# A change to a kernel

A Trainium2 kernel in raw Bass for eight cores. Each change is traced through the code before it is run; then its result is given, and at the end why.

## The inputs

From the reference program:

~~~python
D_MODEL = 1024
BATCH = 32
SEQ = 256
DEPTH = 1
DEC_BATCH = 8
DEC_SEQ = 4096
PAST_LEN = 512
GRID_W = 64
D_RNN = 1024
RNN_HEADS = 16
RNN_HEAD_DIM = D_RNN // RNN_HEADS
CONV_W = 4
CONV_LEFT = 2
LRU_C = 8.0
D_GMLP = 1024
GMLP_GROUPS = 8
GMLP_GROUP_DIM = D_GMLP // GMLP_GROUPS
CHUNK = 128
D_FF = 2816
N_MOD = 9
EPS = 1e-6
IN_COLS = 2 * D_RNN + 2 * D_GMLP + 2 * D_MODEL
IN_SPLITS = (D_RNN, 2 * D_RNN, 2 * D_RNN + D_GMLP, 2 * D_RNN + 2 * D_GMLP,
             2 * D_RNN + 2 * D_GMLP + D_MODEL)
kernel_name = "hybrid_rglru_gmlp_diffusion_step"
def setup_inputs(seed: int = 0) -> dict:
    key = jax.random.key(seed)
    ks = jax.random.split(key, 40)
    nrm = lambda k, shape, s: jax.random.normal(k, shape, jnp.float32) * s
    gain = lambda k, shape: 1.0 + 0.02 * jax.random.normal(k, shape, jnp.float32)
    L = DEPTH
    a0 = jax.random.uniform(ks[18], (L, 2, D_RNN), jnp.float32, 0.9, 0.999)
    return {
        "x_prompt": nrm(ks[0], (BATCH, SEQ, D_MODEL), 1.0),
        "x_sample": nrm(ks[1], (DEC_BATCH, DEC_SEQ, D_MODEL), 1.0),
        "state_rnn_fwd": nrm(ks[2], (DEC_BATCH, DEPTH, D_RNN), 1.0),
        "state_rnn_bwd": nrm(ks[3], (DEC_BATCH, DEPTH, D_RNN), 1.0),
        "c": nrm(ks[4], (DEC_BATCH, D_MODEL), 1.0),
        "c_ctx": nrm(ks[5], (D_MODEL,), 1.0),
        "w_mod": nrm(ks[6], (L, D_MODEL, N_MOD * D_MODEL), D_MODEL ** -0.5),
        "b_mod": nrm(ks[7], (L, N_MOD * D_MODEL), 0.02),
        "norm1": gain(ks[8], (L, D_MODEL)),
        "norm2": gain(ks[9], (L, D_MODEL)),
        "norm3": gain(ks[10], (L, D_MODEL)),
        "ff1_gate": nrm(ks[11], (L, D_MODEL, D_FF), D_MODEL ** -0.5),
        "ff1_up": nrm(ks[12], (L, D_MODEL, D_FF), D_MODEL ** -0.5),
        "ff1_down": nrm(ks[13], (L, D_FF, D_MODEL), D_FF ** -0.5),
        "w_in": nrm(ks[14], (L, D_MODEL, IN_COLS), D_MODEL ** -0.5),
        "conv_w": nrm(ks[15], (L, CONV_W, D_RNN), CONV_W ** -0.5),
        "conv_b": nrm(ks[16], (L, D_RNN), 0.02),
        "w_r": nrm(ks[17], (L, 2, RNN_HEADS, RNN_HEAD_DIM, RNN_HEAD_DIM), RNN_HEAD_DIM ** -0.5),
        "b_r": nrm(ks[19], (L, 2, D_RNN), 0.02),
        "w_i": nrm(ks[20], (L, 2, RNN_HEADS, RNN_HEAD_DIM, RNN_HEAD_DIM), RNN_HEAD_DIM ** -0.5),
        "b_i": nrm(ks[21], (L, 2, D_RNN), 0.02),
        "lam": jnp.log(a0 / (1.0 - a0)),
        "gmlp_norm": gain(ks[22], (L, D_GMLP)),
        "w_s": nrm(ks[23], (L, GMLP_GROUPS, CHUNK, CHUNK), CHUNK ** -0.5),
        "b_s": gain(ks[24], (L, GMLP_GROUPS, CHUNK)),
        "w_br": nrm(ks[25], (L, D_RNN, D_MODEL), D_RNN ** -0.5),
        "w_bg": nrm(ks[26], (L, D_GMLP, D_MODEL), D_GMLP ** -0.5),
        "w_out": nrm(ks[27], (L, D_MODEL, D_MODEL), D_MODEL ** -0.5),
        "ff2_gate": nrm(ks[28], (L, D_MODEL, D_FF), D_MODEL ** -0.5),
        "ff2_up": nrm(ks[29], (L, D_MODEL, D_FF), D_MODEL ** -0.5),
        "ff2_down": nrm(ks[30], (L, D_FF, D_MODEL), D_FF ** -0.5),
        "norm_f": gain(ks[31], (D_MODEL,)),
    }
~~~

## The kernel

This version passes the check below. Parts that the changes do not touch are left out, as marked.

~~~python
import contextlib
import math
import numpy as np
import concourse.bass as bass
import concourse.mybir as mybir
from concourse.bass_utils import run_bass_kernel_spmd
F32 = mybir.dt.float32
BF16 = mybir.dt.bfloat16
I32 = mybir.dt.int32
AF = mybir.ActivationFunctionType
ALU = mybir.AluOpType
D = 1024
DFF = 2816
NJ = DFF // 128
NT = 10
EPS = 1e-6
# ... lines 17 to 22 stand in the diff
    def __init__(self, vb, f):
        self.vb = vb
        self.f = f
    def get(self):
        return self.f(self.vb.b)
class VB:
# ... lines 29 to 33 left out
def res(x):
    return x.get() if isinstance(x, Lazy) else x
class Prog:
    ENG = ("pe", "act", "dve", "pool", "sp")
    def __init__(self):
        self.ops = []
# ... lines 40 to 43 left out
        self.first = False
        self.groups = {}
    def add(self, eng, emit, reads=(), writes=(), dma=False, dur=0.1, tbl=None, cost=0.0, vbs=()):
        i = len(self.ops)
        deps = set()
        lw = self.last_w
        rd = self.readers
        for k in reads:
# ... lines 52 to 57 stand in the diff
                deps.add(j)
            r = rd.get(k)
            if r:
                deps.update(r)
        deps.discard(i)
        for k in reads:
            r = rd.get(k)
            if r is None:
                r = rd[k] = []
            r.append(i)
        for k in writes:
            lw[k] = i
            rd[k] = []
        for v in vbs:
            v.left += 1
        g = self.grp if eng == "act" and tbl is not None else None
        if g is not None:
            n = self.groups.setdefault(g, [0, 0])
            n[1] += 1
            if self.first:
# ... lines 78 to 84 stand in the diff
        left = [0] * n
        for i, op in enumerate(ops):
            left[i] = len(op["deps"])
            for d in op["deps"]:
                succ[d].append(i)
        ready = {e: [] for e in self.ENG}
        rt = [0.0] * n
# ... lines 92 to 103 left out
        def at(e, i):
# ... lines 105 to 122 left out
        while len(order) < n:
# ... lines 124 to 141 left out
            t0, e = best
# ... lines 143 to 161 left out
            dur = op["dur"]
# ... lines 163 to 171 left out
            for v in opens(op):
                banks.sort()
                _, v.b, prev = banks.pop(0)
                if prev is not None:
                    op["deps"].update(prev.users)
            end = t0 + dur
            free[e] = end
            if op["dma"]:
                st = max(end, dma_free)
                dma_free = st + op["cost"]
                end = dma_free + dma_lat
            for v in op["vbs"]:
                v.left -= 1
                v.users.append(i)
                if v.left == 0:
                    banks.append((end + lat, v.b, v))
            order.append(i)
# ... lines 189 to 196 stand in the diff
            newpos[i] = p
        out = []
        for i in order:
            op = ops[i]
            op["deps"] = {newpos[d] for d in op["deps"]}
            out.append(op)
        self.ops = out
        self.end = max(free.values())
    def build(self, nc, stack, dma_ring):
        ops = self.ops
        n_dma = {e: 0 for e in self.ENG}
        dma_ops = {e: [] for e in self.ENG}
        for i, op in enumerate(ops):
            if op["dma"]:
# ... lines 211 to 221 left out
        for i, op in enumerate(ops):
# ... lines 223 to 225 left out
            for d in sorted(op["deps"], reverse=True):
# ... lines 227 to 237 left out
                waits.append(d)
# ... lines 239 to 266 left out
        def run(engname, eng):
            for i, op in enumerate(ops):
                if op["eng"] != engname:
                    continue
                for d in op["waits"]:
                    sem, val, _ = ops[d]["sig"]
                    eng.wait_ge(sem, val)
# ... lines 274 to 277 left out
            if engname in dsem:
                n = n_dma[engname]
                K = dma_ring[engname]
                for j in range(min(n, K)):
                    last_n = ((n - 1 - j) // K) * K + j
                    eng.wait_ge(dsem[engname][j], 16 * (last_n // K + 1))
# ... lines 284 to 298 left out
def build_nc():
    nc = bass.Bass("TRN2", target_bir_lowering=False)
    P = Prog()
    def din(name, shape):
        return nc.dram_tensor(name, list(shape), F32, kind="ExternalInput").ap()
    def dout(name, shape):
        return nc.dram_tensor(name, list(shape), F32, kind="ExternalOutput").ap()
    def dscr(name, shape, dt):
        return nc.dram_tensor(name, list(shape), dt, kind="Internal").ap()
    xin = din("xin", [NT, 128, 4096])
    vecs = din("vecs", [128, 256])
    gvb_d = din("gvb", [128, D])
    bs_d = din("bs", [1, D])
# ... lines 312 to 316 left out
    PIECES = {"mod": (18, 4096), "gu1": (11, 4096), "wd1": (8, 2816), "wx": (2, 4096), "wg": (2, 4096),
              "wv": (2, 4096), "wu": (2, 4096), "f1": (4, 4096), "f2": (4, 4096), "wo": (2, 4096),
              "gu2": (11, 4096), "wd2": (8, 2816)}
    WSRC = {k: din("w_" + k, [n, 128, m]) for k, (n, m) in PIECES.items()}
    WSCR = {k: dscr("s_" + k, [n, 128, m], BF16) for k, (n, m) in PIECES.items() if k != "mod"}
# ... lines 322 to 328 left out
    with contextlib.ExitStack() as top:
        INFO = {}
        cur = [16640]
        def al(name, shape, dt, at=None):
            n = int(np.prod(shape[1:])) * (2 if dt == BF16 else 4)
            off = cur[0] if at is None else at
            if at is None:
                cur[0] += (n + GR - 1) // GR * GR
            h = nc.alloc_sbuf_tensor_at(name, list(shape), dt, offset=off)
            INFO[h[:].name] = (off, 2 if dt == BF16 else 4)
            return h
        PS = top.enter_context(nc.psum_tensor("PS", [128, 8, 512], F32))
        psname = PS[:].name
        def keys(ap):
            if isinstance(ap, Lazy):
                return [("vb", ap.vb.i)]
            st = ap.ap
            row = st[0][0]
            lo = hi = ap.offset % row
# ... lines 348 to 355 left out
        def ks(*aps):
            out = []
            for a in aps:
                if a is not None and not isinstance(a, (int, float)):
                    out.extend(keys(a))
            return out
        def vbs(*aps):
            return tuple({a.vb.i: a.vb for a in aps if isinstance(a, Lazy)}.values())
        def cols(ap):
            ap = ap.f(0) if isinstance(ap, Lazy) else ap
            n = 1
            for _, m in ap.ap[1:]:
                n *= m
            return n
# ... lines 370 to 373 left out
        def bank(v):
            return Lazy(v, lambda b: PS[:, b, :])
        def bankc(v, lo, hi):
            return Lazy(v, lambda b: PS[:, b, lo:hi])
        def mm(out, pairs, rd, start=True, stop=True, claim=(), before=None):
            def emit(e):
                n = len(pairs)
                ins = None
                o = res(out)
                for i, (l, rh) in enumerate(pairs):
                    ins = e.matmul(o, lhsT=l, rhs=rh, start=(start and i == 0), stop=(stop and i == n - 1))
                return ins
            P.add("pe", emit, ks(*rd) + ([("vo", before.i)] if before else []), ks(out, *claim) + [("vo", out.vb.i)], dur=len(pairs) * max(0.064, 0.000421 * cols(out)), vbs=vbs(out))
        TSET = {AF.Silu: 1, AF.Tanh: 3, AF.Gelu_apprx_tanh: 2, AF.Exp: 4, AF.Ln: 4, AF.Square: 7, AF.Copy: 7, AF.Identity: 7,
                AF.Sigmoid: 8, AF.Sin: 1}
        def act(out, in_, func, bias=None, scale=None, accum=None, claim=()):
            def emit(e):
                kw = {}
                if bias is not None:
                    kw["bias"] = bias
                if scale is not None:
                    kw["scale"] = scale
                if accum is not None:
                    kw["accum_out"] = accum
                return e.activation(out=out, in_=res(in_), func=func, **kw)
            P.add("act", emit, ks(in_, bias, scale), ks(out, accum, *claim), dur=0.17 + 0.00085 * cols(out) + (0.1 if bias is not None else 0.0),
                  tbl=TSET[func], vbs=vbs(in_))
        def tt(eng, out, in0, in1, op):
            P.add(eng, lambda e: e.tensor_tensor(out=out, in0=res(in0), in1=res(in1), op=op), ks(in0, in1), ks(out),
# ... lines 403 to 418 stand in the diff
        def dcost(ap, scale):
            sz = 2 if ap.dtype == BF16 else 4
            n = 1
            for _, m in ap.ap:
                n *= m
            return n * sz * scale / DMABW
        def ld(eng, out, in_, r=(), cast=False):
            P.add(eng, lambda e: e.dma_start(out=out, in_=in_), list(r), ks(out), dma=True, dur=ISSUE[eng],
                  cost=dcost(out, 2.6 if cast else 1.0))
        def st(eng, out, in_, w=()):
            P.add(eng, lambda e: e.dma_start(out=out, in_=in_), ks(in_), list(w), dma=True, dur=ISSUE[eng], cost=dcost(in_, 1.0))
        XG = [al("XG%d" % i, [128, 8, 512], F32) for i in range(2)]
        XM = al("XM", [128, 8, 512], BF16)
        HM = al("HM", [128, 8, 512], BF16)
        YG = al("YG", [128, 8, 512], BF16)
        ZB = al("ZB", [128, 8, 512], BF16)
        SQ = al("SQ", [128, 8, 512], BF16)
        NW = 4
        WR = [al("WR%d" % i, [128, 4096], BF16) for i in range(NW)]
        off = lambda t: INFO[t[:].name][0]
        hoff = [cur[0], cur[0] + NJ * 1024]
# ... lines 440 to 442 left out
        UT = [al("UT%d" % i, [128, 512], F32, at=hoff[0] + 8192 + 2048 * i) for i in range(4)]
        soff = cur[0]
        cur[0] = soff + 25344
        class Pool:
            def __init__(self, tag, spec):
                self.r = {}
                for nm, (n, cols, dt, at) in spec.items():
                    sz = cols * (2 if dt == BF16 else 4)
                    self.r[nm] = [al("%s%s%d" % (tag, nm, i), [128, cols], dt, at=at + sz * i) for i in range(n)]
                self.i = {nm: 0 for nm in spec}
            def get(self, nm):
                i = self.i[nm]
                self.i[nm] = i + 1
                return self.r[nm][i % len(self.r[nm])]
# ... lines 457 to 475 stand in the diff
        NTMP = 4
        TMP = [al("TMP%d" % i, [128, 512], F32) for i in range(NTMP)]
        BD = al("BD", [128, 2, 2, 8, 128], BF16)
        GVB = al("GVB", [128, D], F32)
        WST = al("WST", [128, 8, 128], BF16)
        BSH = al("BSH", [2, 8, 128], BF16)
# ... lines 482 to 499 left out
        XRC = al("XRC", [128, 8, 4], F32)
# ... lines 501 to 503 left out
        SB2 = al("SB2", [128, 8, 2], BF16)
        tcnt = [0]
        def temp():
            t = TMP[tcnt[0] % NTMP]
            tcnt[0] += 1
            return t
        def cond(t):
            return 0 if t < 8 else 1
        def sh_ap(c_, k, m):
            return MOD[:, c_, 3 * k * 8 + m:3 * k * 8 + m + 1]
# ... lines 514 to 536 stand in the diff
                        for kc in range(8):
                            ins = e.matmul(PS[:, b.b, (4 * h + m) * 2:(4 * h + m) * 2 + 2],
# ... lines 539 to 545 stand in the diff
                k = i // 3
                if i % 3 == 1:
                    stt(NS[:, c_, k, :], MOD[:, c_, 8 * i:8 * i + 8], 1.0, VT[:, R_N1 + 8 * k:R_N1 + 8 * k + 8], ALU.add, ALU.mult)
                elif i % 3 == 2:
                    ts("dve", GH[:, c_, k, :], MOD[:, c_, 8 * i:8 * i + 8], 0.5, None, ALU.mult)
        def norm_sq(xg, hh):
            act(SQ[:, 4 * hh:4 * hh + 4, :], xg[:, 4 * hh:4 * hh + 4, :], AF.Square)
        def norm_mm():
            b = nb()
            mm(bank(b), [(ONES[:], SQ[:, m, :]) for m in range(8)], [SQ[:], ONES[:]])
            return b
        def norm_rs(b, rs):
            act(rs[:], bank(b), AF.Ln, bias=EPSC[:, 0:1], scale=1.0 / D)
            act(rs[:], rs[:], AF.Exp, scale=-0.5)
# ... lines 560 to 573 left out
        def ff_gu(which, tiles, first):
            hold = {}
            def step(j):
# ... lines 577 to 580 left out
                for (xm, h) in tiles:
# ... lines 582 to 584 left out
                    sg = temp()
                    for (b, a) in ((bg, 0), (bu, 1)):
                        mm(bank(b), [(wv[:, a, kc, jj * 128:(jj + 1) * 128], xm[:, kc, :]) for kc in range(8)], [w[:], xm[:]],
                           claim=(sg[:],) if a == 0 else (), before=bg if a == 1 else None)
# ... lines 589 to 610 left out
        def wx_keys(i):
            return [("W", "wx", i, q) for q in range(4)]
        def wx_slice(pl, c, first):
            sl = pl.get("WX")
            i, q = c // 4, c % 4
            src = slice(q * 1024, (q + 1) * 1024)
            if first:
                ld("pool", sl[:], WSRC["wx"][i][:, src], cast=True)
                st("sp", WSCR["wx"][i][:, src], sl[:], [("W", "wx", i, q)])
            else:
                ld("sp", sl[:], WSCR["wx"][i][:, src], [("W", "wx", i, q)])
# ... lines 622 to 654 stand in the diff
            xc, xcb = xcv
            dc = 8 * d + c
            th = pl.get("TH")
            ti = pl.get("TI")
            spans = [(0, 512)] + ([(512, 513)] if W > 512 else [])
            for lo, hi in spans:
                for kind, dst, hb in ((0, th, HBR), (1, ti, HBI)):
                    b = nb()
                    mm(bankc(b, 0, hi - lo), [(BD[:, d, kind, c, :], xcb[:, s0 + lo:s0 + hi])],
                       [BD[:, d, kind, c, :], xcb[:, s0 + lo:s0 + hi]])
                    act(dst[:, lo:hi], bankc(b, 0, hi - lo), AF.Tanh, bias=hb[:, dc:dc + 1], scale=0.5)
            jobs[(p, c, d)] = dict(th=th, ti=ti, W=W, xc=xc[:, s0:s0 + W], dc=dc)
        def ix(j):
            W = j["W"]
            stt(j["ti"][:, 0:W], j["ti"][:, 0:W], 1.0, j["xc"], ALU.add, ALU.mult)
        def ex1(pl, j, g):
            W, dc = j["W"], j["dc"]
            A = j["th"][:, 0:W]
            j["bb"] = pl.get("BB")
            P.grp, P.first = g, True
            act(A, A, AF.Exp, bias=L4[:, dc:dc + 1], scale=L4[:, dc:dc + 1], claim=(j["bb"][:, 0:W],))
            P.grp, P.first = None, False
            j["g"] = g
            stt(j["bb"][:, 0:W], A, 0.99999994, A, ALU.min, ALU.mult)
        def ex2(j):
            B = j["bb"][:, 0:j["W"]]
# ... lines 681 to 683 left out
        def ex3(j):
            B = j["bb"][:, 0:j["W"]]
# ... lines 686 to 688 left out
        def bx(j):
            W = j["W"]
# ... lines 691 to 694 left out
        def scan_f(p, c, j):
            bb, A, W, h = j["bb"], j["th"], j["W"], j["ti"]
# ... lines 697 to 707 left out
        def scan_b(p, c, j):
            bb, A, h = j["bb"], j["th"], j["ti"]
# ... lines 710 to 719 left out
        def yr(c, jb, hf, g):
            bb = jb["ti"][:, 0:512]
            tt("dve", bb, bb, hf, ALU.add)
            tt("dve", g[:, c, :], g[:, c, :], bb, ALU.mult)
        clock = [0.0]
        def weave(main, sides):
# ... lines 726 to 728 left out
            t0 = clock[0]
# ... lines 730 to 743 left out
        tk8 = lambda t: t[:].rearrange("p a b -> p (a b)")
        def ld_x(t, xg):
            ld("sp", tk8(xg), xin[t])
# ... lines 747 to 773 left out
        def gr_steps(Ts, first):
            held = {}
            def step(T, c):
# ... lines 777 to 781 left out
                hm = T["hm"]
# ... lines 783 to 785 left out
        def v_steps(Ts, first):
            held = {}
            def step(T, n):
                if "w" not in held:
                    held["w"] = [piece("wv", 0, first), piece("wv", 1, first)]
                hm, vn = T["hm"], T["vn"]
# ... lines 792 to 808 left out
        def u_steps(Ts, first):
# ... lines 810 to 812 left out
            def um(T, g):
# ... lines 814 to 819 left out
                hm = T["hm"]
# ... lines 821 to 823 left out
            def mix(T, g):
                b = nb()
                vn = T["vn"]
                def emit(e):
# ... lines 828 to 844 left out
        def f_steps(loop, Ts, first):
            held = {}
            kind = "f1" if loop == 1 else "f2"
            def step(T, f):
# ... lines 849 to 851 left out
                hm, m2 = T["hm"], T["m2"]
# ... lines 853 to 858 left out
                src = T["yg"] if loop == 1 else T["gg"]
# ... lines 860 to 863 left out
                else:
                    m1 = temp()
                    stt(m1[:], ta[:], 1.0, bank(bo), ALU.add, ALU.mult)
                    tt("dve", T["yg"][:, f, :], m1[:], m2[:, f, :], ALU.add)
            return [(3.5, lambda T=T, f=f: step(T, f)) for f in range(8) for T in Ts]
        def out_steps(Ts, first):
            held = {}
            def step(T, m):
                if m % 4 == 0 and m not in held:
                    held[m] = held[m + 1] = held[m + 2] = held[m + 3] = piece("wo", m // 4, first)
                w = held[m]
                xg = T["xg"]
                o = (m % 4) * 1024
                b = nb()
                mg = T["yg"]
                mm(bank(b), [(w[:, o + kc * 128:o + (kc + 1) * 128], mg[:, kc, :]) for kc in range(8)], [w[:], mg[:]])
                stt(xg[:, m, :], bank(b), GH[:, cond(T["t"]), 1, m:m + 1], xg[:, m, :], ALU.mult, ALU.add)
# ... lines 881 to 887 stand in the diff
        memset("dve", LNH[:], math.log(0.5))
        memset("dve", EPSC[:], EPS)
        for c_ in range(2):
            act(SB2[:, :, c_], VT[:, 8 * c_:8 * c_ + 8], AF.Silu)
        sg_ = TMP[0][:, 0:16]
        act(sg_, VT[:, R_LAM:R_LAM + 16], AF.Sigmoid)
        act(LL[:], sg_, AF.Ln)
# ... lines 895 to 916 stand in the diff
        P.add("pool", lambda e: e.iota(RI[:], [[1, 64]], base=0, channel_multiplier=0), (), ks(RI[:]))
        cp("dve", QF, QI[:])
        cp("dve", RV, RI[:])
        act(FR, QF, AF.Exp, scale=-math.log(10000.0) / 256.0)
        for q2 in range(2):
            ts("dve", ANG[:, q2, :], RV, FR[:, q2:q2 + 1], None, ALU.mult)
        ts("dve", ANG[:, 2:4, :], ANG[:, 0:2, :], math.pi / 2, None, ALU.add)
        ts("dve", TQ, ANG, 1.0 / (2 * math.pi), 0.5, ALU.mult, ALU.add)
        cp("dve", KI[:], TQ)
        cp("dve", KF, KI[:])
        tt("dve", CM, KF, TQ, ALU.is_gt)
        tt("dve", KF, KF, CM, ALU.subtract)
        stt(ANG, KF, -2 * math.pi, ANG, ALU.mult, ALU.add)
        ts("dve", ANG, ANG, 3.14159, -3.14159, ALU.min, ALU.max)
        act(TAB[:], ANG, AF.Sin)
        for m in range(8):
            norm_apply(8, XG[0], 0, RS[0], XM, m)
# ... lines 934 to 939 stand in the diff
            lob = al("BSLO", [1, D], BF16, at=INFO[lo[:].name][0])
            tt("dve", lob[:], GVB[0:1, :], hi, ALU.subtract)
            st("sp", BSHS[0:1, :], hi, ["BSHS0"])
            st("sp", BSHS[1:2, :], lob[:], ["BSHS1"])
        def consts():
            ld("sp", BSH[:].rearrange("o g p -> o (g p)"), BSHS[:, :], ["BSHS0", "BSHS1"])
            ld("sp", GVB[:], gvb_d[:, :])
            ld("pool", WST[:].rearrange("p g q -> p (g q)"), wst_d[:, :])
            for d in range(2):
# ... lines 949 to 962 stand in the diff
            norm_apply(8, XG[0], 1, RS[0], HM, m)
        st_xa("sp", 8, XG[0])
# ... lines 965 to 1002 stand in the diff
            norm_rs(norm_mm(), RS[1])
# ... lines 1004 to 1018 stand in the diff
        ld_xa(8, XG[1])
        main = f_steps(2, Ts, True) + out_steps(Ts, True)
        sides = [(56.5, lambda: ld_xa(9, XG[0])), (56.6, lambda: ld("sp", tk8(XM), XM3[2], [("XM3", 2)]))]
        sides += [(72, lambda: st("pool", XB[0], tk8(XG[1]), [("XB", 0)]))]
        weave(main, sides)
        def n1_sides(t, xg, tl):
            r = [(tl, lambda: ld_x(t, xg))]
            for m in range(8):
                r.append((50 + 1.4 * m, lambda m=m: pos_add(t, xg, m)))
            r += norm_sides(t, 0, xg, RS[0], XM, 62, 66, 70, 77, 2.2)
            return r
        for A in range(8):
            xg = XG[A % 2]
            xo = XG[1 - A % 2]
            p = A - 1
            main = ff_gu(1, [(XM, H[0])], False) + ff_d(1, [(A, xg, H[0])], False)
# ... lines 1035 to 1041 stand in the diff
                sides = norm_sides(p, 1, xo, RS[1], HM, None, 0.1, 5, 6, 1.4)
                sides += [(0.2, lambda p=p, xo=xo: st_xa("pool", p, xo)), (18, lambda p=p: st_hm(p, HM))]
                held = {}
                def fconv(p, c, held):
                    if c % 4 == 0:
                        slot = held["w"] = WR[wcnt[0] % NW]
                        wcnt[0] += 1
                        ld("sp", slot[:], WSCR["wx"][c // 4], wx_keys(c // 4))
                    conv(PF, p, c, HM, held["w"], (c % 4) * 1024, J)
                    a, n, s0 = win(p)
                    st("pool", XCS[c][:, a:a + n], J[(p, c)][0][:, s0:s0 + n], [("XC", c, p)])
                def fscan(p, c):
                    j = J[(p, c, 0)]
# ... lines 1055 to 1057 left out
                    st("pool", HFS[c][:, a:a + n], j["ti"][:, s0:s0 + n], [("HF", c, p)])
                def fe1(p, c):
                    j = J[(p, c, 0)]
                    ex1(PF, j, (p, GF(p, c), 0 if (p, c, 1) not in J else 1))
                    ex2(j)
                    ex3(j)
                for c in range(8):
                    t0 = 19 + 5.6 * c
                    sides += [(t0, lambda p=p, c=c, held=held: fconv(p, c, held)),
# ... lines 1067 to 1072 stand in the diff
                sides += [(30, lambda: ld("sp", tk8(YG), XM3[1], [("XM3", 1)])), (60, lambda: ld("sp", tk8(XG[0]), XB[0], [("XB", 0)])),
                          (77, lambda: ld("sp", tk8(XM), XM3[0], [("XM3", 0)]))]
            sides.append((100, lambda xg=xg: norm_sq(xg, 0)))
            weave(main, sides)
        T7 = TC(7, 0, HM, YG, ZB, XG[0])
        T6 = TC(6, 0, HM, YG, ZB, XG[1])
        Ts = {t: TC(t, 0, HM, YG, ZB, XG[(7 - t) % 2]) for t in range(8)}
        T7, T6 = Ts[7], Ts[6]
        main = (ff_gu(2, [(XM, H[0]), (YG, H[1])], True) + ff_d(2, [(8, XG[0], H[0]), (9, XG[1], H[1])], True)
                + v_steps([T7], False) + u_steps([T7], False) + f_steps(1, [T7], False) + f_steps(2, [T7], False)
                + out_steps([T7], False) + v_steps([T6], False) + u_steps([T6], False) + gr_steps([T6], False))
        sides = norm_sides(7, 1, XG[1], RS[1], HM, None, 0.1, 7, 8, 1.4)
        sides += [(0.2, lambda: st_xa("sp", 7, XG[1])), (30, lambda: ld("sp", tk8(XG[1]), XB[1], [("XB", 1)]))]
# ... lines 1086 to 1110 left out
        for c in range(8):
            t0 = 36 + 22 * c
# ... lines 1113 to 1123 left out
        def b_ldxc(p, c):
            xc = PF.get("XC")
# ... lines 1126 to 1137 left out
        def b_gate(p, c):
            xc, xcb = J[(p, c)]
# ... lines 1140 to 1151 left out
        for A in range(7, -1, -1):
# ... lines 1153 to 1155 left out
            if A >= 1:
                B = A - 1
                T = Ts[B]
                main += f_steps(1, [T], False) + f_steps(2, [T], False) + out_steps([T], False)
                for c in range(8):
                    t0 = 6 + 8.3 * c
                    sides += [(t0 - 10, lambda B=B, c=c: b_ldxc(B, c)), (t0, lambda B=B, c=c: b_gate(B, c)),
                              (t0 + 7.5, lambda B=B, c=c: ix(J[(B, c, 1)])),
                              (74 + 4.5 * c, lambda B=B, c=c: b_ldhf(B, c)),
                              (77 + 4.5 * c, lambda B=B, c=c: b_e1(B, c)), (82.5 + 4.5 * c, lambda B=B, c=c: b_scan(B, c))]
                sides.append((40, lambda B=B, T=T: ld_xa(B, T["xg"])))
                sides += norm_sides(B, 2, T["xg"], RS[1], XM, 178, 186, 190, 193, 2.2)
                if A >= 2:
                    C = A - 2
# ... lines 1170 to 1176 stand in the diff
    f = lambda a: np.ascontiguousarray(np.asarray(a, dtype=np.float32))
    x_prompt, x_sample = f(inputs["x_prompt"]), f(inputs["x_sample"])
    c, c_ctx = f(inputs["c"]), f(inputs["c_ctx"])
    sf, sbw = f(inputs["state_rnn_fwd"]), f(inputs["state_rnn_bwd"])
    g = lambda n: f(inputs[n])[0]
    def kn(w):
# ... lines 1183 to 1218 left out
    for kind, nm in enumerate(("w_r", "w_i")):
# ... lines 1220 to 1250 left out
def kernel(**inputs):
    maps = make_in_maps(inputs)
    nc = build_nc()
    res = run_bass_kernel_spmd(nc, maps, core_ids=list(range(8)))
# ... lines 1255 to 1266 left out
~~~

## The check

Each version is built for the chip and then run in the instruction-level simulator with its race detector on. The run must end, and the outputs must be finite and agree with the reference within bounds. A version can fail by a data race, a semaphore race, a deadlock, NaN or inf, wrong values, a read of memory that it has not written, or a refusal by the build. The simulator fills memory that was never written with NaN and refuses most reads of bytes that still belong to an earlier tile.

## Change 1, to the kernel above

~~~diff
--- before.py
+++ after.py
@@ -17,6 +17,7 @@
 GR = 32
 DMABW = 270000.0
 SWITCH_BIAS = 6.0
+PE_LAT = 0.15
 R_C0, R_C1, R_BMOD, R_N1, R_N2, R_N3, R_NF = 0, 8, 16, 88, 96, 104, 112
 R_CW, R_CB, R_BR, R_BI, R_LAM, R_SF, R_SB = 128, 160, 168, 184, 200, 216, 224
 class Lazy:
@@ -52,6 +53,10 @@
             j = lw.get(k)
             if j is not None:
                 deps.add(j)
+            if type(k) is tuple and k[0] == "vb":
+                for j in rd.get(k, ()):
+                    if self.ops[j]["eng"] != eng:
+                        deps.add(j)
         for k in writes:
             j = lw.get(k)
             if j is not None:
@@ -78,7 +83,7 @@
                 n[0] += 1
         self.ops.append(dict(eng=eng, emit=emit, dma=dma, deps=deps, dur=dur, tbl=tbl, cost=cost, vbs=vbs, t=self.now, i=i,
                              grp=g, first=g is not None and self.first))
-    def schedule(self, nbanks, lat, dma_lat, switch, bias):
+    def schedule(self, nbanks, lat, pe_lat, dma_lat, switch, bias):
         ops = self.ops
         n = len(ops)
         succ = [[] for _ in range(n)]
@@ -189,8 +194,9 @@
             op["sim"] = (t0, end)
             for j in succ[i]:
                 left[j] -= 1
-                if rt[j] < end + lat:
-                    rt[j] = end + lat
+                w = end + (pe_lat if ops[j]["eng"] == "pe" and op["eng"] != "pe" else lat)
+                if rt[j] < w:
+                    rt[j] = w
                 if left[j] == 0:
                     unlock(j)
         for p, i in enumerate(order):
@@ -403,16 +409,16 @@
                   dur=0.15 + 0.00104 * cols(out), vbs=vbs(in0, in1))
         def ts(eng, out, in0, s1, s2, op0, op1=None):
             if op1 is None:
-                P.add(eng, lambda e: e.tensor_scalar(out=out, in0=in0, scalar1=s1, scalar2=None, op0=op0), ks(in0, s1), ks(out),
-                      dur=0.15 + 0.0008 * cols(out))
+                P.add(eng, lambda e: e.tensor_scalar(out=out, in0=res(in0), scalar1=s1, scalar2=None, op0=op0), ks(in0, s1), ks(out),
+                      dur=0.15 + 0.0008 * cols(out), vbs=vbs(in0))
             else:
-                P.add(eng, lambda e: e.tensor_scalar(out=out, in0=in0, scalar1=s1, scalar2=s2, op0=op0, op1=op1),
-                      ks(in0, s1, s2), ks(out), dur=0.15 + 0.0008 * cols(out))
+                P.add(eng, lambda e: e.tensor_scalar(out=out, in0=res(in0), scalar1=s1, scalar2=s2, op0=op0, op1=op1),
+                      ks(in0, s1, s2), ks(out), dur=0.15 + 0.0008 * cols(out), vbs=vbs(in0))
         def stt(out, in0, scalar, in1, op0, op1):
             P.add("dve", lambda e: e.scalar_tensor_tensor(out=out, in0=res(in0), scalar=scalar, in1=res(in1), op0=op0, op1=op1),
                   ks(in0, scalar, in1), ks(out), dur=0.18 + 0.0011 * cols(out), vbs=vbs(in0, in1))
         def cp(eng, out, in_):
-            P.add(eng, lambda e: e.tensor_copy(out=out, in_=in_), ks(in_), ks(out), dur=0.12 + 0.0005 * cols(out))
+            P.add(eng, lambda e: e.tensor_copy(out=out, in_=res(in_)), ks(in_), ks(out), dur=0.12 + 0.0005 * cols(out), vbs=vbs(in_))
         def memset(eng, ap, val):
             P.add(eng, lambda e: e.memset(ap, val), (), ks(ap), dur=0.1 + 0.0005 * cols(ap))
         ISSUE = {"sp": 0.08, "act": 0.08, "pool": 0.9}
@@ -457,19 +463,17 @@
         o = hoff[1]
         PF = Pool("F", {"TH": (8, 520, F32, o), "TI": (8, 520, F32, o + 16640), "BB": (3, 520, F32, o + 33280),
                         "XC": (3, 520, F32, o + 39520), "XCB": (2, 528, BF16, o + 45760), "HF": (3, 512, F32, o + 39520)})
-        PF.r["XR"] = PF.r["BB"]
-        PF.i["XR"] = 0
         assert o + 47872 <= cur[0]
         sq = off(SQ)
         PD = Pool("D", {"TH": (4, 520, F32, soff), "TI": (4, 520, F32, soff + 8320), "BB": (3, 520, F32, soff + 16640),
                         "XC": (2, 520, F32, sq), "XCB": (2, 528, BF16, sq + 4160), "WX": (1, 1024, BF16, soff + 22912)})
-        PD.r["XR"] = PD.r["BB"]
-        PD.i["XR"] = 0
         x0, x1 = off(XG[0]), off(XG[1])
         PC = Pool("C", {"TH": (4, 520, F32, soff), "TI": (4, 520, F32, soff + 8320), "BB": (4, 520, F32, soff + 16640),
-                        "XC": (4, 520, F32, x1), "XCB": (4, 528, BF16, x1 + 8320), "XR": (2, 520, F32, x0 + 8192),
-                        "WX": (1, 1024, BF16, x1 + 12544)})
-        PC.r["WX"].append(al("CWX1", [128, 1024], BF16, at=x0 + 12416))
+                        "XC": (3, 520, F32, x0 + 8192), "XCB": (1, 528, BF16, x0 + 14432), "WX": (3, 1024, BF16, hoff[1] + 16384)})
+        PC.r["XC"].append(al("CXC3", [128, 520], F32, at=hoff[0] + 16384))
+        PC.r["WX"].append(al("CWX3", [128, 1024], BF16, at=hoff[0] + 18464))
+        PC.r["XCB"].append(al("CXCB1", [128, 528], BF16, at=hoff[0] + 20512))
+        PC.r["XCB"] += [al("CXCB%d" % (2 + i), [128, 528], BF16, at=x1 + 1056 * i) for i in range(2)]
         G9 = al("G9", [128, 8, 512], BF16, at=x0)
         XGT = al("XGT", [128, 8, 512], F32, at=soff)
         RS = [al("RS%d" % i, [128, 512], F32) for i in range(2)]
@@ -514,23 +518,45 @@
         def vt(r):
             return VT[:, r:r + 1]
         wcnt = [0]
+        STQ = []
+        stc = [0]
         def piece(kind, idx, first=False):
             slot = WR[wcnt[0] % NW]
             wcnt[0] += 1
             n = PIECES[kind][1]
-            if first:
+            if first and STQ:
+                for q in range(2):
+                    z = slice(q * n // 2, (q + 1) * n // 2)
+                    sg = STQ[stc[0] % len(STQ)]
+                    stc[0] += 1
+                    ld("sp", sg[:, 0:n // 2], WSRC[kind][idx][:, z])
+                    cp("dve", slot[:, z], sg[:, 0:n // 2])
+                if kind != "mod":
+                    st("pool", WSCR[kind][idx], slot[:, 0:n], [("W", kind, idx)])
+            elif first:
                 ld("pool", slot[:, 0:n], WSRC[kind][idx], cast=True)
                 if kind != "mod":
                     st("sp", WSCR[kind][idx], slot[:, 0:n], [("W", kind, idx)])
             else:
                 ld("sp", slot[:, 0:n], WSCR[kind][idx], [("W", kind, idx)])
             return slot
-        def precast(kind, idx):
-            P.add("pool", lambda e: e.dma_start(out=WSCR[kind][idx], in_=WSRC[kind][idx]), [], [("W", kind, idx)], dma=True)
-        def mod_group(i):
+        def mod_group(i, slots=None, stage=None):
             b = nb()
             for h in range(2):
-                w = piece("mod", 2 * i + h, True)
+                if slots is None:
+                    w = piece("mod", 2 * i + h, True)
+                else:
+                    w = slots[h]
+                    if stage is None:
+                        ld("pool", w[:], WSRC["mod"][2 * i + h], cast=True)
+                    else:
+                        ld("sp", stage[h][:], WSRC["mod"][2 * i + h])
+                        for q in range(2):
+                            z = slice(2048 * q, 2048 * q + 2048)
+                            if q == 0:
+                                cp("dve", w[:, z], stage[h][:, z])
+                            else:
+                                act(w[:, z], stage[h][:, z], AF.Copy)
                 def emit(e, w=w, h=h):
                     ins = None
                     for m in range(4):
@@ -539,7 +565,7 @@
                                            lhsT=w[:, kc * 512 + m * 128:kc * 512 + (m + 1) * 128], rhs=SB2[:, kc, :],
                                            start=(kc == 0), stop=(kc == 7))
                     return ins
-                P.add("pe", emit, ks(w[:], SB2[:]), ks(bank(b)), dur=2.1, vbs=(b,))
+                P.add("pe", emit, ks(w[:], SB2[:]), ks(bank(b)), dur=1.1, vbs=(b,))
             for c_ in range(2):
                 pv = Lazy(b, lambda q, c_=c_: PS[:, q, 0:16].rearrange("p (r c) -> p r c", c=2)[:, :, c_])
                 tt("dve", MOD[:, c_, 8 * i:8 * i + 8], pv, VT[:, R_BMOD + 8 * i:R_BMOD + 8 * i + 8], ALU.add)
@@ -622,33 +648,31 @@
             return sl, 0
         def conv(pl, p, c, hm, w, o, jobs):
             b = nb()
-            mm(bank(b), [(w[:, o + kc * 128:o + (kc + 1) * 128], hm[:, kc, :]) for kc in range(8)], [w[:, o:o + 1024], hm[:]])
-            xr = pl.get("XR")
             xc = pl.get("XC")
             xcb = pl.get("XCB")
+            mm(bank(b), [(w[:, o + kc * 128:o + (kc + 1) * 128], hm[:, kc, :]) for kc in range(8)], [w[:, o:o + 1024], hm[:]],
+               claim=(xc[:, 0:512],))
             W = width(p)
+            tap = lambda k: vt(R_CW + 8 * k + c)
             if p < 8:
-                if p == 0:
-                    memset("dve", xr[:, 0:3], 0.0)
-                else:
-                    cp("dve", xr[:, 0:3], XRC[:, c, 0:3])
-                act(xr[:, 3:515], bank(b), AF.Copy)
+                act(xc[:, 0:512], bank(b), AF.Identity, bias=vt(R_CB + c), scale=tap(3))
+                if p == 7:
+                    ts("dve", xc[:, 512:513], bankc(b, 511, 512), tap(2), vt(R_CB + c), ALU.mult, ALU.add)
+                for k in (2, 1, 0):
+                    n0 = 3 - k
+                    stt(xc[:, n0:512], bankc(b, 0, 512 - n0), tap(k), xc[:, n0:512], ALU.mult, ALU.add)
+                    if p == 7 and k < 2:
+                        stt(xc[:, 512:513], bankc(b, 510 + k - 1, 510 + k), tap(k), xc[:, 512:513], ALU.mult, ALU.add)
+                    if p > 0:
+                        stt(xc[:, 0:n0], XRC[:, c, k:3], tap(k), xc[:, 0:n0], ALU.mult, ALU.add)
                 if p < 7:
-                    act(XRC[:, c, 0:3], bankc(b, 509, 512), AF.Copy)
-                else:
-                    memset("dve", xr[:, 515:516], 0.0)
-                src = [xr[:, k:k + W] for k in range(4)]
-                dst = xc[:, 0:W]
+                    cp("dve", XRC[:, c, 0:3], bankc(b, 509, 512))
             else:
-                x3 = xr[:, 0:518].rearrange("p (s l) -> p s l", l=259)
-                memset("dve", x3[:, :, 0:2], 0.0)
-                memset("dve", x3[:, :, 258:259], 0.0)
-                act(x3[:, :, 2:258], Lazy(b, lambda q: PS[:, q, :].rearrange("p (s l) -> p s l", l=256)), AF.Copy)
-                src = [x3[:, :, k:k + 256] for k in range(4)]
-                dst = xc[:, 0:512].rearrange("p (s l) -> p s l", l=256)
-            ts("dve", dst, src[0], vt(R_CW + c), vt(R_CB + c), ALU.mult, ALU.add)
-            for k in range(1, 4):
-                stt(dst, src[k], vt(R_CW + 8 * k + c), dst, ALU.mult, ALU.add)
+                act(xc[:, 0:512], bank(b), AF.Identity, bias=vt(R_CB + c), scale=tap(2))
+                x3 = xc[:, 0:512].rearrange("p (s l) -> p s l", l=256)
+                for k, lo, hi in ((1, 1, 256), (0, 2, 256), (3, 0, 255)):
+                    stt(x3[:, :, lo:hi], Lazy(b, lambda q, k=k, lo=lo, hi=hi: PS[:, q, :].rearrange("p (s l) -> p s l", l=256)[:, :, lo + k - 2:hi + k - 2]),
+                        tap(k), x3[:, :, lo:hi], ALU.mult, ALU.add)
             act(xcb[:, 0:W], xc[:, 0:W], AF.Copy)
             jobs[(p, c)] = (xc, xcb)
         def gate(pl, p, c, d, xcv, jobs, s0=0, W=512):
@@ -881,7 +905,6 @@
             return [(1.75, lambda T=T, m=m: step(T, m)) for T in Ts for m in range(8)]
         ld("sp", VT[:], vecs[:, :])
         ld_x(8, XG[0])
-        ld("sp", GVB[0:1, :], bs_d[:, :])
         memset("dve", ONES[:], 1.0)
         memset("dve", NEGH[:], -0.5)
         memset("dve", ONEC[:], 1.0)
@@ -895,22 +918,26 @@
         ts("dve", L4[:], LL[:], 4.0, None, ALU.mult)
         ts("dve", HBR[:], VT[:, R_BR:R_BR + 16], 0.5, None, ALU.mult)
         ts("dve", HBI[:], VT[:, R_BI:R_BI + 16], 0.5, None, ALU.mult)
-        mod_group(0)
-        mod_group(1)
-        ld("pool", tk8(XG[1]), xin[9])
+        STG = [al("STG%d" % i, [128, 4096], F32, at=hoff[0] + 16384 * i) for i in range(4)]
+        MS = [al("MS%d" % i, [128, 4096], BF16, at=off(t)) for i, t in enumerate((XM, YG, HM, ZB))]
+        mod_group(0, MS[0:2], STG[0:2])
+        mod_group(1, MS[2:4], STG[2:4])
+        for nm, at in (("0", off(BD)), ("1", off(GVB)), ("2", soff + 16384), ("3", off(HM))):
+            STQ.append(al("STQ" + nm, [128, 2048], F32, at=at))
+        ld_x(9, XG[1])
         for i in range(2):
             norm_sq(XG[i], 0)
             norm_sq(XG[i], 1)
             norm_rs(norm_mm(), RS[i])
-        QI = al("QI", [128, 2], I32, at=hoff[0])
-        SCR = al("SCR", [128, 2048], F32, at=hoff[0] + 4096)
+        QI = al("QI", [128, 2], I32, at=off(WST))
+        SCR = al("SCR", [128, 1280], F32, at=off(BD))
         QF = SCR[:, 0:2]
         FR = SCR[:, 32:34]
-        RI = al("RI", [128, 64], I32, at=hoff[0] + 128)
+        RI = al("RI", [128, 64], I32, at=off(WST) + 128)
         RV = SCR[:, 64:128]
         ANG = SCR[:, 256:512].rearrange("p (a b) -> p a b", b=64)
         TQ = SCR[:, 512:768].rearrange("p (a b) -> p a b", b=64)
-        KI = al("KI", [128, 4, 64], I32, at=hoff[0] + 1024)
+        KI = al("KI", [128, 4, 64], I32, at=off(WST) + 512)
         KF = SCR[:, 768:1024].rearrange("p (a b) -> p a b", b=64)
         CM = SCR[:, 1024:1280].rearrange("p (a b) -> p a b", b=64)
         P.add("pool", lambda e: e.iota(QI[:], [[128, 2]], base=0, channel_multiplier=1), (), ks(QI[:]))
@@ -934,6 +961,7 @@
         for m in range(8):
             norm_apply(9, XG[1], 0, RS[1], YG, m)
         def bsh():
+            ld("sp", GVB[0:1, :], bs_d[:, :])
             hi = BSH[0:1, :, :].rearrange("o g p -> o (g p)")
             cp("dve", hi, GVB[0:1, :])
             lo = TMP[0]
@@ -949,14 +977,17 @@
                 ld("pool", BD[:, d].rearrange("p a c n -> p (a c n)"), bd_d[d])
         T8 = TC(8, 0, HM, YG, ZB, XG[1])
         T9 = TC(9, 1, XM, SQ, G9, XG[0])
-        sides = [(20, bsh), (60, lambda: ld_x(0, XGT)), (150, consts),
-                 (62, lambda: mod_group(2)), (120, lambda: mod_group(3)), (165, lambda: mod_group(4))]
+        sides = [(60, lambda: ld_x(0, XGT)),
+                 (45, lambda: mod_group(2)), (100, lambda: mod_group(3)), (140, lambda: mod_group(4))]
         for m in range(8):
             sides.append((90 + 2 * m, lambda m=m: pos_add(0, XGT, m)))
         sides += norm_sides(0, 0, XGT, RS[0], ZB, 108, 112, 118, 122, 3)
         sides.append((150, lambda: st("sp", XM3[2], tk8(ZB), [("XM3", 2)])))
-        sides.append((205, lambda: norm_sq(XG[0], 0)))
+        sides += [(205, lambda: norm_sq(XG[0], 0))]
         weave(ff_gu(1, [(XM, H[0]), (YG, H[1])], True) + ff_d(1, [(8, XG[0], H[0]), (9, XG[1], H[1])], True), sides)
+        STQ.clear()
+        bsh()
+        consts()
         norm_sq(XG[0], 1)
         norm_rs(norm_mm(), RS[0])
         for m in range(8):
@@ -965,38 +996,47 @@
         J = {}
         def GF(p, c):
             return c // 2
-        def c_front(c):
-            w, o = wx_slice(PC, c, True)
-            for T in (T8, T9):
+        WXH = {}
+        def c_front(k):
+            T = (T8, T9)[k % 2]
+            for c in (2 * (k // 2), 2 * (k // 2) + 1):
+                if k % 2 == 0:
+                    WXH[c] = wx_slice(PC, c, True)
+                w, o = WXH[c]
                 conv(PC, T["t"], c, T["hm"], w, o, J)
-        def c_gates(c):
+        def kk(k):
+            return 8 + k % 2, (2 * (k // 2), 2 * (k // 2) + 1)
+        def c_gates(k):
+            t, cs = kk(k)
             for d in range(2):
-                for T in (T8, T9):
-                    gate(PC, T["t"], c, d, J[(T["t"], c)], J)
-        def jobs(c):
-            return [J[(t, c, d)] for d in range(2) for t in (8, 9)]
-        def c_ix(c):
-            for j in jobs(c):
+                for c in cs:
+                    gate(PC, t, c, d, J[(t, c)], J)
+        def jobs(k):
+            t, cs = kk(k)
+            return [J[(t, c, d)] for d in range(2) for c in cs]
+        def c_ix(k):
+            for j in jobs(k):
                 ix(j)
-        def c_e1(c):
-            for j in jobs(c):
-                ex1(PC, j, ("C", c))
-        def c_e2(c):
-            for j in jobs(c):
+        def c_e1(k):
+            for j in jobs(k):
+                ex1(PC, j, ("C", k))
+        def c_e2(k):
+            for j in jobs(k):
                 ex2(j)
-            for j in jobs(c):
+            for j in jobs(k):
                 ex3(j)
-        def c_scan(c):
-            for j in jobs(c):
+        def c_scan(k):
+            t, cs = kk(k)
+            for j in jobs(k):
                 bx(j)
-            for t in (8, 9):
+            for c in cs:
                 scan_f(t, c, J[(t, c, 0)])
-            for t in (8, 9):
+            for c in cs:
                 scan_b(t, c, J[(t, c, 1)])
-        def c_yr(c):
-            for T in (T8, T9):
-                t = T["t"]
-                yr(c, J[(t, c, 1)], J[(t, c, 0)]["ti"][:, 0:512], T["gg"])
+        def c_yr(k):
+            t, cs = kk(k)
+            for c in cs:
+                yr(c, J[(t, c, 1)], J[(t, c, 0)]["ti"][:, 0:512], (T8, T9)[k % 2]["gg"])
         def n9():
             norm_sq(XG[1], 0)
             norm_sq(XG[1], 1)
@@ -1004,15 +1044,15 @@
             for m in range(8):
                 norm_apply(9, XG[1], 1, RS[1], XM, m)
             st_xa("sp", 9, XG[1])
-        sides = [(0, n9), (15, lambda: c_front(0)), (26, lambda: c_gates(0)), (30, lambda: c_ix(0))]
+        sides = [(2, n9), (1, lambda: c_front(0)), (9, lambda: c_gates(0)), (13, lambda: c_ix(0))]
         for c in range(8):
-            t0 = 34 + 22 * c
+            t0 = 17 + 22 * c
             sides += [(t0, lambda c=c: c_e1(c)), (t0 + 3.5, lambda c=c: c_e2(c)), (t0 + 9, lambda c=c: c_scan(c)),
                       (t0 + 12, lambda c=c: c_yr(c))]
             if c < 7:
                 sides += [(t0 + 3, lambda c=c: c_front(c + 1)), (t0 + 13, lambda c=c: c_gates(c + 1)),
                           (t0 + 18, lambda c=c: c_ix(c + 1))]
-        sides += [(100, lambda: mod_group(5)), (165, lambda: mod_group(6)), (215, lambda: mod_group(7))]
+        sides += [(100, lambda: mod_group(5)), (150, lambda: mod_group(6)), (180, lambda: mod_group(7))]
         Ts = [T8, T9]
         main = gr_steps(Ts, True) + v_steps(Ts, True) + u_steps(Ts, True) + f_steps(1, Ts, True)
         weave(main, sides)
@@ -1035,7 +1075,7 @@
             if A == 0:
                 sides = norm_sides(8, 2, XG[1], RS[0], HM, 0.1, 0.2, 4, 6, 1.2) + norm_sides(9, 2, XG[0], RS[1], ZB, 4.1, 4.2, 8, 16, 1.2)
                 sides += [(17, lambda: st("pool", XM3[0], tk8(HM), [("XM3", 0)])), (26, lambda: st("pool", XM3[1], tk8(ZB), [("XM3", 1)])), (0.1, lambda: st("pool", XB[1], tk8(XG[0]), [("XB", 1)])),
-                          (28, lambda: ld_x(0, XG[0])), (30, lambda: mod_group(8))]
+                          (28, lambda: ld_x(0, XG[0]))]
                 for m in range(8):
                     sides.append((40 + 1.2 * m, lambda m=m: pos_add(0, XG[0], m)))
             else:
@@ -1067,6 +1107,8 @@
                               (t0 + 7.9, lambda p=p, c=c: gate(PF, p, c, 0, J[(p, c)], J)),
                               (t0 + 12.9, lambda p=p, c=c: ix(J[(p, c, 0)])),
                               (77 + 4.5 * c, lambda p=p, c=c: fe1(p, c)), (82.5 + 4.5 * c, lambda p=p, c=c: fscan(p, c))]
+            if A == 3:
+                sides.append((40, lambda: mod_group(8)))
             if A < 7:
                 sides += n1_sides(A + 1, xo, 30)
             else:
@@ -1170,7 +1212,7 @@
                     sides.append((170.5, lambda C=C: ld_hm(C)))
                     main += v_steps([Ts[C]], False) + u_steps([Ts[C]], False) + gr_steps([Ts[C]], False)
             weave(main, sides)
-        P.schedule(8, 0.1, 2.0, 1.3, SWITCH_BIAS)
+        P.schedule(8, 0.1, PE_LAT, 2.0, 1.3, SWITCH_BIAS)
         P.build(nc, top, {"sp": 16, "act": 4, "pool": 16, "pe": 1, "dve": 1})
     return nc
 def make_in_maps(inputs):
~~~

### Trace

1. The hunks.
- `PE_LAT` and a new `schedule` argument: ready-time estimate.
- `add`: a read of a `("vb", i)` key also depends on earlier readers from other engines.
- `ts`, `cp`: accept PSUM operands.
- Pools: `XR` removed; `PC` `XC`, `XCB`, `WX` moved into x0, x1, `hoff[0]`, `hoff[1]`.
- `piece`: fp32 staging through `STQ`, DVE cast, store from pool; `precast` removed.
- `mod_group`: `slots`/`stage` path with `STG`, `MS`; dur 1.1.
- `conv`: taps read from PSUM; `XRC` filled by DVE.
- Load of `GVB[0:1]` moved into `bsh`.
- `STG`, `MS`, `STQ` aliases; `QI`, `RI`, `KI` in `WST`, `SCR` in `BD`.
- `bsh`, `consts` moved after the first weave.
- Context loop regrouped by k; side times moved; `mod_group(8)` moved to A == 3.

2. How order is made. `keys` gives SBUF keys from the `INFO` offset (`lo = hi = ap.offset % row`, the rest left out), and `GR = 32`. Aliases therefore share keys, and order follows program order. Between SBUF aliases, a fault needs a clobber of live data in program order or an untracked access. `weave` is mostly left out; side times are read as positions along `main`.

3. PSUM readers in `conv`. ACT reads `bank(b)`, then DVE reads it. The Trainium skill, PSUM — Partial Sum Buffer, states that ACT-read against DVE-read on one bank and quadrant collides. Every DVE reader comes after the ACT read in program order, and the new `add` lines give it a dependency on that read. `vbs=vbs(in0)` and `vbs=vbs(in_)` keep the bank allocated until the last reader. Each `stt` has at most one PSUM tensor and an SBUF pointer scalar, which is legal.

4. Conv values, p < 8. The old code gives `dst[j] = sum tap_k * xr[j+k]`, with `xr[j+3] = ps[j]`. Tap 3 then pairs with ps[j], which matches the ACT line. Tap k uses ps[j-(3-k)] for j ≥ n0: widths are 512-n0 on both sides. For j < n0 it uses `XRC[j+k]`, that is `XRC[k:3]`, of width n0. For p == 0 these terms were zero and are skipped. The `cp` into `XRC` follows the reads.
Column 512 at p == 7: tap 2 uses xr[514] = ps[511], tap 1 ps[510], tap 0 ps[509], tap 3 zero. `bankc(b, 510 + k - 1, 510 + k)` gives 510:511 for k=1 and 509:510 for k=0. The `ts` writes column 512 before the adds.

5. Conv values, p ≥ 8. The old code gives tap k × ps[j+k-2]. k=1: out 1:256, in 0:255. k=0: out 2:256, in 0:254. k=3: out 0:255, in 1:256. All three match, and lambda defaults bind k, lo, hi.

6. Staging addresses. `hoff[1] = hoff[0] + 22528`. `soff` is `hoff[0] + 45056` if two H buffers are reserved (line left out); the assert `o + 47872 <= cur[0]` fits that: 22528 + 47872 = 70400 = 45056 + 25344. `STG` ends at `hoff[0] + 65536`, inside that range. `STQ2` spans soff+16384 to soff+24576, below 25344 and above `XGT` (16384 bytes). `STQ0` equals `BD`, 8192 bytes. `STQ3` equals `HM`, 8192 bytes. `HM` is rewritten by `norm_apply(8, XG[0], 1, ...)` only after `STQ.clear()`.

7. `STQ1` is 8192 bytes at `off(GVB)`: `GVB` 4096, `WST` 2048, `BSH` 2048, exactly 8192. It does not reach the later constants. `QI`, `RI` and `KI` (512 + 1024 = 1536 bytes) fit in `WST`; `SCR` (5120 bytes) fits in `BD`. The table code ending in `act(TAB[:], ...)` is added before the weave's first `piece`, so staging loads wait on its reads. `bsh` and `consts` run after the last staged piece and reload `GVB`, `BSH`, `WST`, `BD`. `bsh` loads `GVB[0:1]` before its `cp`.

8. `MS` covers XM, YG, HM, ZB. Both `mod_group` calls precede `norm_apply` into XM and YG. Each `w` half is written by `cp` or `act` under the name that the matmul reads. In `piece`, n = 2816 gives halves 0:1408 and 1408:2816, each within `sg` (2048). The pool store is bf16 to bf16. `AF.Copy` shares table id 7 with Square. `SB2` is written before.

9. `PC` addresses. In x0: `G9` 0–8192, `XC` 8192–14432, `XCB` 14432–15488, all below 16384. `WX` ×3 spans `hoff[1]`+16384 to +22528, ending at soff. In `hoff[0]`: 16384–18464, 18464–20512, 20512–21568, below 22528 and above `UT` (8192–16384). Do the `vn`/`m2` buffers reach these ranges? `TC` is left out. The printed sizes, 8192 per [128, 8, 512] bf16 tile, leave 16384 upward free if two such tiles sit in each half.

10. `CXCB2`/`CXCB3` sit at x1+0..2112, while XG[1] holds tile 9 until `n9` ends. `c_front(0)` at time 1 comes before `n9` at time 2. It takes `XCB` indices 0 and 1, in x0 and `hoff[0]`. `c_front(1)` runs at 17 + 3 = 20 and takes indices 2 and 3, after `st_xa("sp", 9, XG[1])`. The x0 slots are written after `st_xa("sp", 8, XG[0])`. `c_front(0)` reads HM (T8), and `c_front(1)` reads XM after `n9` has written it. `ld_xa(8, XG[1])` follows the weave.

11. Ring lifetimes.
- `XC`, ring of 4, two per front: front(k+1) at t0(k)+3, `ix` at t0(k)+18. Front(k+3) reuses the slots at t0(k)+47.
- `XCB`: the gates at t0(k)+13 precede the same reuse.
- `TH`/`TI`, four per step: gates(k+1) at t0+13 follows `c_yr(k)` at t0+12.
- `WX`, ring of 4: loaded at even k and last read at k+1. k=0 takes slots 0 and 1, k=2 slots 2 and 3, k=4 slots 0 and 1 again, after front(1).
- Coverage: k=7 gives t=9, c=6,7, so all 16 pairs are visited.

12. `c_yr` needs the gate in `gg[c]` first. `gr_steps` begins `main`; its body and order are left out. `c_yr(0)` now runs at 29 on tile 8, c = 0, 1; it ran at 46 before. At about 1.75 per step, 16 steps end near 28. T8's first chunks fall early in either loop order. `c_yr(1)` runs at 51.

13. Modulation timing. Group 2 feeds `GH[:, :, 0]` for `ff_d`, and groups 3 and 4 feed norm 2; all move earlier. Groups 5–7 stay in the context weave, ahead of `out_steps` and norm 3. Group 8 feeds `GH[:, :, 2]`, first read by `ff_d(2, ...)` after the A loop, so A == 3 is early enough. Does `mod_group(8)` at time 40 rotate `WR` over the `held["w"]` of `fconv`? The slot taken at 19 is last read at 19 + 5.6·3 = 35.8. The next is taken at 41.4, after the two mod pieces, and is last read at 58.2, so it is untouched by them. A `gu1` piece held by `ff_gu` across its two `jj` steps sees three allocations (two mod, one wx) in a ring of 4. It is overwritten only at a fourth, the next `gu1` piece, taken once it is done.

14. Deadlock. New edges point backwards in program order. Each conv holds one bank, with readers that depend on `xc`, which the matmul claims. The `xcb` write does not hold the bank. `PE_LAT` changes the ready-time estimates by which `schedule` picks the order; an op is still placed only after its dependencies.

15. Weighing. No printed line gives a certain fault. The riskiest new access is the write of `CXCB2`/`CXCB3` over XG[1]. It is closed by `(2, n9)` preceding `c_front(1)` at 20 and by ring indices 0 and 1 avoiding x1. Next come `STQ1` filling exactly 8192 bytes, and the `hoff` placements against the unprinted `TC`. The forecast is a pass.

Verdict before the run: it passes the check (chance of passing: 66 in 100).

### Result

The version passed the check. It also gave the right result on a Trainium2 chip.

## Why change 1 passed

A near version failed with a data race:

~~~text
PsumBankConflict: PSUM bank conflict (core 0): DVE READ(PS) and the earlier Activation READ(PS) both use PSUM bank 3, partitions 0-31, and nothing orders them: the earlier instruction is Activation instruction #479 and engine DVE is only synchronized with Activation instructions through #478.
Prior Instruction I-21205 : ACT Activation out=[dt.float32@FXC0_83_set:[[520, 128], [1, 512]]] in=[dt.float32@PS_set+1536:[[4096, 128], [1, 512]], dt.float32@VT_143_set+160:[[256, 128], [1, 1]], dt.float32@VT_143_set+152:[[256, 128], [1, 1]], 0] func=ActivationFunctionType.Identity  update:S[s_act]++1
[cut]
~~~

From that version to this one:

~~~diff
--- before.py
+++ after.py
@@ -54,4 +54,8 @@
             if j is not None:
                 deps.add(j)
+            if type(k) is tuple and k[0] == "vb":
+                for j in rd.get(k, ()):
+                    if self.ops[j]["eng"] != eng:
+                        deps.add(j)
         for k in writes:
             j = lw.get(k)
~~~

The most fragile place is the new `conv`, where ScalarE and VectorE read one PSUM bank; before the change both readers were `act`. The Trainium skill, PSUM — Partial Sum Buffer, states that two engines on one bank and quadrant collide, even read against read; the message applies the same rule. The lines under `k[0] == "vb"` in `add` make each reader depend on earlier readers from other engines.

The near version lacks those lines. Its message names I-21205, an Identity into `FXC0` reading `PS_set+1536` (3 × 512, bank 3), `VT+160` (`R_CB`) and `VT+152` (`R_CW` + 24, `tap(3)`). That is `act(xc[:, 0:512], bank(b), AF.Identity, ...)` with c = 0, p < 8, pool `PF`.

The VectorE instruction is cut. It is likely `cp("dve", XRC[:, c, 0:3], bankc(b, 509, 512))` at p == 0. The tap `stt` calls on columns below 512 read `xc` columns that the activation writes, so they already follow it. At p == 7 the `ts` and `stt` calls on column 512 touch only `xc[:, 512:513]`, which the activation does not write, so they need the new edge as well. For p > 0 the `cp` follows the `stt` calls that read `XRC`. At p == 0 those are skipped, so without the new edge the `cp` depends on the matmul but not on the activation, and `schedule` may place it beside that activation. The same lines stand in the passing version, ordered by that edge.

The trace in hindsight. Step 3 decided it, citing the bank rule and the new `add` lines, though it did not single out the readers that need them. Step 14 is false in "readers that depend on `xc`": the `cp` into `XRC` neither reads nor writes `xc`, and at p == 7 the calls on column 512 touch a column that the matmul does not claim. Step 15 ranked the `CXCB2`/`CXCB3` overlay riskiest; the near run points to the shared bank. The byte counts and side times recount correctly. Steps 2, 6, 9, 12 and 13 rested on left-out lines (`keys`, `weave`, the `soff` reservation, `TC`, `gr_steps`, `ff_gu`), and step 12's "about 1.75 per step" was a guess. The pass and the chip result settle the doubts on `TC` overlap and gate order for these inputs.

To carry over. When a change gives a PSUM bank readers on a second engine under a hand-written dependency tracker, check each reader, edge trips included, for an edge to the other engine's read. Read-after-write and write-after-read tracking alone leaves read-read pairs unordered.
